# A change to a kernel

A Trainium2 kernel in raw Bass. Each change is traced through the code before it is run; then its result is given, and at the end why.

## The inputs

From the reference program:

~~~python
D_MODEL = 2048
BATCH = 1
SEQ = 512
DEPTH = 1
DEC_BATCH = 8
DEC_SEQ = 8
PAST_LEN = 512
PAGE_SIZE = 128
HEAD_DIM = 128
ATTN_HEADS = 8
DIL_GROUPS = ((128, 1), (512, 4), (2048, 16))
N_DIL = len(DIL_GROUPS)
ATTN_WIDTH = ATTN_HEADS * HEAD_DIM
QKV_WIDTH = N_DIL * ATTN_WIDTH
CHUNK = 128
GMLP_GROUPS = 8
GMLP_GROUP_DIM = 128
GMLP_WIDTH = GMLP_GROUPS * GMLP_GROUP_DIM
ROPE_THETA = 10000.0
LN_EPS = 1e-5
DN_ALPHA = float(2 * DEPTH) ** 0.25
DN_BETA = float(8 * DEPTH) ** -0.25
SPLIT_SIZES = (QKV_WIDTH, QKV_WIDTH, QKV_WIDTH, ATTN_WIDTH, GMLP_WIDTH, GMLP_WIDTH, GMLP_WIDTH, D_MODEL, D_MODEL)
SPLIT_POINTS = tuple(int(s) for s in np.cumsum(SPLIT_SIZES)[:-1])
IN_WIDTH = int(sum(SPLIT_SIZES))
kernel_name = "gated_dilated_attn_gmlp_deepnorm_step"
_drawn_inputs = setup_inputs
def setup_inputs(seed: int = 0) -> dict:
    key = jax.random.key(seed)
    ks = jax.random.split(key, 24)
    f32 = jnp.float32
    def nrm(k, shape, scale):
        return jax.random.normal(k, shape, f32) * scale
    inp = {}
    inp['x_prompt'] = nrm(ks[0], (BATCH, SEQ, D_MODEL), 1.0)
    inp['x_sample'] = nrm(ks[1], (DEC_BATCH, DEC_SEQ, D_MODEL), 1.0)
    for g, (win, _) in enumerate(DIL_GROUPS):
        keep = min(win, PAST_LEN)
        shp = (DEPTH, DEC_BATCH, keep, ATTN_HEADS, HEAD_DIM)
        inp['cache_k_w%d' % win] = nrm(ks[2 + 2 * g], shp, 1.0)
        inp['cache_v_w%d' % win] = nrm(ks[3 + 2 * g], shp, 1.0)
    inp['w_in'] = nrm(ks[8], (DEPTH, D_MODEL, IN_WIDTH), D_MODEL ** -0.5)
    inp['b_in'] = nrm(ks[9], (DEPTH, IN_WIDTH), 0.01)
    inp['w_s'] = nrm(ks[10], (DEPTH, GMLP_GROUPS, CHUNK, CHUNK), CHUNK ** -0.5)
    inp['b_s'] = 1.0 + nrm(ks[11], (DEPTH, GMLP_GROUPS, CHUNK), 0.1)
    inp['ln_v_g'] = 1.0 + nrm(ks[12], (DEPTH, GMLP_WIDTH), 0.05)
    inp['ln_v_b'] = nrm(ks[13], (DEPTH, GMLP_WIDTH), 0.02)
    inp['w_o_a'] = nrm(ks[14], (DEPTH, GMLP_WIDTH, D_MODEL), DN_BETA * GMLP_WIDTH ** -0.5)
    inp['w_o_b'] = nrm(ks[15], (DEPTH, ATTN_WIDTH, D_MODEL), DN_BETA * ATTN_WIDTH ** -0.5)
    inp['w_out'] = nrm(ks[16], (DEPTH, D_MODEL, D_MODEL), DN_BETA * D_MODEL ** -0.5)
    inp['ln_g'] = 1.0 + nrm(ks[17], (DEPTH, D_MODEL), 0.05)
    inp['ln_b'] = nrm(ks[18], (DEPTH, D_MODEL), 0.02)
    return inp
def setup_inputs(seed=0):
    import zlib
    import numpy as np
    out = dict(_drawn_inputs(seed))
    spreads = {}
    factors = {'cache_k_w128': 8.0,
     'cache_v_w128': 8.0,
     'cache_k_w512': 8.0,
     'cache_v_w512': 8.0,
     'cache_k_w2048': 8.0,
     'cache_v_w2048': 8.0,
     'b_in': 4.732,
     'b_s': 8.0,
     'ln_v_b': 2.754,
     'w_o_b': 3.869,
     'ln_b': 2.846}
    for name, (base, spread) in spreads.items():
        noise = np.random.default_rng([zlib.crc32(name.encode()), seed]).standard_normal(out[name].shape)
        drawn = base * np.exp(spread * noise) if base else spread * noise
        out[name] = __import__('jax').numpy.asarray(drawn.astype(out[name].dtype))
    for name, factor in factors.items():
        out[name] = (out[name] * factor).astype(out[name].dtype)
    return out
~~~

## The kernel

This version passes the check below. Parts that the changes do not touch are left out, as marked.

~~~python
from contextlib import ExitStack
import numpy as np
import concourse.bass as bass
from concourse import mybir
F32 = mybir.dt.float32
F32R = mybir.dt.float32r
ALU = mybir.AluOpType
ACT = mybir.ActivationFunctionType
P = 128
D = 2048
SEQ = 512
DEC_B = 8
# ... lines 13 to 15 left out
HALF = TOK // 2
# ... lines 17 to 19 left out
HK = KB // 2
# ... lines 21 to 35 left out
A11, A12, A22, A21, S1, S2, S3, S4 = 0, 1, 2, 3, 3, 4, 5, 6
OPERAND = (A11, A12, S2, S1, S3, A22, S4)
# ... lines 38 to 87 left out
def half_cols(h):
    return slice(h * (D // 2), (h + 1) * (D // 2))
def build(nc, x_t, x_res, near_k, ones_k, units_k, cache_v, w_in, bias_t, w_st, w8_t, b_s, ln_v_g, ln_v_b, w_o_a, w_o_b,
# ... lines 91 to 100 left out
    with ExitStack() as ctx:
        sem = lambda name: ctx.enter_context(nc.semaphore(name))
# ... lines 103 to 115 left out
        QUAD = 4 * HK * HALF
# ... lines 117 to 120 left out
        R = WT + 5 * 4096 + 6 * 4096
        R2 = WT + 3 * RING * 2048
        xh = [sb(f"xh{i}", [P, HK, HALF], X1 + i * QUAD, F32R) for i in range(7)]
        xl = [sb(f"xl{i}", [P, HK, HALF], X1 + (13 - i) * QUAD, F32R) for i in range(7)]
        xf = [sb(f"xf{i}", [P, HK, HALF], X1 + (13 - i) * QUAD) for i in range(7)]
        x_as = lambda i: xf[i][:]
# ... lines 127 to 134 left out
        xs = [sb(f"xs{i}", [P, HK, HALF], R + 3 * 1152 + 4608 + i * QUAD) for i in range(3)]
# ... lines 136 to 204 left out
        x_in = [sem(f"x_in{i}") for i in range(5)]
        x_sum, x_round, x_split = sem("x_sum"), sem("x_round"), sem("x_split")
# ... lines 207 to 231 left out
        merged, b_product = sem("merged"), sem("b_product")
        vn_in, lnv_in, tg_in, mix_in, mix_ready = sem("vn_in"), sem("lnv_in"), sem("tg_in"), sem("mix_in"), sem("mix_ready")
        v_var, v_sqrt, v_norm, gv_stored = sem("v_var"), sem("v_sqrt"), sem("v_norm"), sem("gv_stored")
        mixed_out, mixed_read = sem("mixed_out"), sem("mixed_read")
        y_mixed, y_ready, ya_round, ya_split = sem("y_mixed"), sem("y_ready"), sem("ya_round"), sem("ya_split")
        m_round, m_split = sem("m_round"), sem("m_split")
        out_read_acc, out_turned, out_read = sem("out_read_acc"), sem("out_turned"), sem("out_read")
        xn_in = [sem("xn_in0"), sem("xn_in1")]
        ln_in, o_var, o_sqrt = sem("ln_in"), sem("o_var"), sem("o_sqrt")
        o_norm_v, o_norm_p, o_stored = sem("o_norm_v"), sem("o_norm_p"), sem("o_stored")
        o_gained, o_centred = sem("o_gained"), sem("o_centred")
        o_scaled, o_stats = sem("o_scaled"), sem("o_stats")
        block = ctx.enter_context(nc.Block())
        ds = bass.ds
        def pair_cols(f, k):
            if k is None:
                return COL_VA + 2 * f * P, COL_VA + (2 * f + 1) * P
            first, second = ((0, COL_K), (COL_V, COL_V + WIDTH), (WIDTH, COL_K + WIDTH), (COL_V + 2 * WIDTH, COL_ZB),
                             (2 * WIDTH, COL_K + 2 * WIDTH), (COL_U, COL_ZA))[k]
            return first + f * P, second + f * P
        def heads(eng, head):
            head(0)
            with eng.Fori(1, 7) as f:
                head(f)
            head(7)
        def frames(frame):
            for h in range(HEADS):
                frame(h + 1, h % 2)
        def is_at(f, n):
            return isinstance(f, int) and f == n
        def gate_block(f, j):
            return 4 * (f - 1) + j
        @block.sync
        def _(sp):
            def half_of(w, half, col):
                return w[0, half * HK * P:(half + 1) * HK * P, ds(col, P)].rearrange("(k p) n -> p k n", p=P)
            sp.dma_start(xs[0][:, 0:4, :], x_t[A11][:, 0:4, :]).then_inc(x_in[0], 16)
            c1, c2 = pair_cols(0, None)
            sp.dma_start(buf_a[:], half_of(w_in, 0, c1)).then_inc(b_in[0], 16)
# ... lines 271 to 280 stand in the diff
                sp.wait_ge(b_sum, 4 * p)
                sp.dma_start(buf_a[:], half_of(w_in, 0, c1)).then_inc(b_in[0], 16)
                sp.wait_ge(b_split, PRODUCTS * p - 2)
                sp.dma_start(buf_b[:], half_of(w_in, 0, c2)).then_inc(b_in[1], 16)
                sp.wait_ge(b_split, PRODUCTS * p - 1)
                sp.dma_start(buf_c[:], half_of(w_in, 1, c1)).then_inc(b_in[2], 16)
                sp.wait_ge(b_split, PRODUCTS * p)
                sp.dma_start(buf_d[:], half_of(w_in, 1, c2)).then_inc(b_in[3], 16)
            for i in range(1, VA_PAIRS):
                load_pair(i, i, None)
            def head(f):
# ... lines 292 to 298 stand in the diff
                        sp.dma_start(xpre[:], x_t[A21]).then_inc(pre_in, 16)
            heads(sp, head)
            def load(q, src):
                if q < 2:
                    sp.wait_ge(b_split, PRODUCTS * PAIRS_ALL - 4)
                    sp.wait_ge(b_sum, 4 * PAIRS_ALL)
                elif q == 2:
                    sp.wait_ge(b_split, PRODUCTS * PAIRS_ALL - 2)
                else:
                    sp.wait_ge(w_split, q - RING + 1)
                sp.dma_start(raw[:, q % RING, :, :], src).then_inc(w_loaded[q % RING], 16)
            def quarter_of(w, k, col):
                return w[0, k * P:(k + QB) * P, ds(col, P)].rearrange("(k p) n -> p k n", p=P)
            def store_gate(n):
                sp.wait_ge(acc_read, n + 1)
                sp.dma_start(gate_d[n], gstage[:]).then_inc(g_stored, 16)
            def frame(f, par):
                for u in range(QUARTERS):
                    load(QUARTERS * (f - 1) + u,
                         quarter_of(w_in, QB * (u % 4), COL_GA + (gate_block(f, u // 4)) * P))
                    n = gate_block(f, u // 4) - 1
                    if u % 4 == 3 and n >= 0:
                        store_gate(n)
            frames(frame)
            def branch_block(q0, n, w_o):
                for v in range(2):
                    load(q0 + 2 * n + v, quarter_of(w_o, QB * v, n * P))
                if q0 == Q_B and n == 1:
                    store_gate(2 * KB - 1)
            def load_gate(n, g):
                if n >= 4:
                    sp.wait_ge(merged, n - 3)
                elif n == 0:
                    sp.wait_ge(y_done, HEADS)
                sp.wait_ge(g_stored, 16 * (g + 1))
                sp.dma_start(gbuf[:, n % 4, :], gate_d[g]).then_inc(gate_in[n % 4], 16)
            for n in range(16):
                branch_block(Q_B, n, w_o_b)
                if n > 1:
                    load_gate(n - 2, KB + n - 2)
            for n in range(16):
                branch_block(Q_A, n, w_o_a)
                load_gate(KB + n - 2, (KB + n - 2 + KB) % (2 * KB))
            load_gate(2 * KB - 2, KB - 2)
            load_gate(2 * KB - 1, KB - 1)
            for n in range(16):
                for u in range(4):
                    load(Q_OUT + 4 * n + u, quarter_of(w_out, QB * u, n * P))
            for by, n in ((o_norm_p, 0), (o_norm_v, 0), (o_norm_p, 1), (o_norm_v, 1), (o_norm_p, 2), (o_norm_p, 3),
                          (o_norm_v, 2), (o_norm_p, 4), (o_norm_v, 3), (o_norm_p, 5)):
                c, cols = n // 2 + (2 if by is o_norm_p else 0), half_cols(n % 2)
                rows = tile_rows(c)
                sp.wait_ge(by, n + 1)
                sp.dma_start(y_out[c, 0:rows, cols], res[0:rows, c, cols]).then_inc(o_stored, 16)
            sp.wait_ge(s_stored[0], 96 * HEADS)
            sp.wait_ge(v_stored[0], 16 * (VA_PAIRS + 2 * HEADS))
            sp.wait_ge(v_stored[1], 16 * (VA_PAIRS + HEADS))
            sp.wait_ge(gv_stored, 16)
            sp.wait_ge(o_stored, 160)
        @block.gpsimd
# ... lines 359 to 365 stand in the diff
                pool.wait_ge(item_read, item + 2)
                pool.dma_start(dst, vnat[buf][:]).then_inc(v_stored[buf], 16)
            pool.wait_ge(rest_zero, 2)
            for i in range(VA_PAIRS):
                for n in range(2):
                    if n == 0:
                        pool.wait_ge(acted, i + 1)
                    if i + n > 0:
                        pool.wait_ge(item_turned, 4 * i + 2 * n - 1)
                    pool.tensor_copy(vsort[:].rearrange("p c (r i) -> p c r i", r=4),
                                     stage[i % 2][:, n, 0:SEQ].rearrange("p (r c i) -> p c r i", r=4, c=4)
                                     ).then_inc(v_sorted, 1)
                for n in range(2):
                    store_natural(4 * i + 2 * n, n, vn_d[2 * i + n])
            def head(f):
                def store_stage(par, col, dst):
                    pool.dma_start(dst, stage[par][:, col, :]).then_inc(s_stored[par], 16)
                def store_qk(g):
                    pool.wait_ge(roped, 4 * (GROUPS * f + g + 1))
                    store_stage(0, 0, q_d[ds(f, 1), g].rearrange("o p t -> p (o t)"))
                    store_stage(0, 1, k_out[ds(f, 1), g].rearrange("o p t -> p (o t)"))
                def store_v(g, item, buf):
                    store_natural(item_no(f, item), buf, v_out[ds(f, 1), g].rearrange("o p c d -> p (o c) d"))
                store_qk(0)
                store_v(0, 0, 0)
                store_v(1, 2, 1)
                store_qk(1)
                pool.wait_ge(acted, VA_PAIRS + 3 * f + 1)
                store_stage(1, 1, zb_d[ds(f, 1)].rearrange("o p t -> p (o t)"))
                store_v(2, 5, 0)
                store_qk(2)
                pool.wait_ge(item_read, item_no(f, 8))
                for g in range(2):
                    pool.dma_start(qs_d[ds(f, 1), g].rearrange("o c s d -> s (o c) d"),
                                   qn[SAMP:P, g, :].rearrange("p (c d) -> p c d", d=32)).then_inc(q_stored, 16)
                if not is_at(f, 7):
                    store_product(f)
            def store_product(f):
# ... lines 404 to 433 left out
            def load_units(h, half):
                if 2 * h + half > 0:
                    pool.wait_ge(units_sum, 2 * h + half)
                pool.dma_start(units[:].rearrange("p b t d -> p (b t d)"), units_k[h, half]).then_inc(units_in, 16)
                for c in range(4):
                    pool.dma_start(qu[32 * c:32 * c + 32].rearrange("p b t d -> p (b t) d"),
                                   qs_d[h:h + 1, 1, c, 32 * half:32 * half + 32, :].broadcast_to([32, 32, 32])
# ... lines 441 to 519 left out
            residual(0)
            residual(1)
            pool.wait_ge(m_split, KB)
            pool.dma_start(lng[:], ln_g.broadcast_to([P, D])).then_inc(ln_in, 16)
            pool.dma_start(lnb[:], ln_b.broadcast_to([P, D])).then_inc(ln_in, 16)
            for n in range(2, 16):
                pool.wait_ge(out_read, 2 * n - 2)
                residual(n)
            for n in range(6):
                c, cols = 2 + n // 2, half_cols(n % 2)
                t = res[0:tile_rows(c), c, cols]
                pool.wait_ge(o_gained, n + 1)
                pool.tensor_tensor(t, t, lnb[0:tile_rows(c), cols], ALU.add).then_inc(o_norm_p, 1)
        def pairs(pair):
            for i in range(VA_PAIRS):
                pair(i, i, None, 7 * i, i % 2, ("va", i - 1, None) if i else None)
            def head(f):
                for k in range(HEAD_PAIRS):
                    prev = (("va", VA_PAIRS - 1, None) if is_at(f, 0) else ("uz", f - 1, None), ("qk", f, 0),
                            ("vv", f, None), ("qk", f, 1), ("vz", f, None), ("qk", f, 2))[k]
                    pair(pair_no(f, k), f, k, 7 * (VA_PAIRS + k), k % 2, prev)
            return head
        @block.tensor
        def _(pe):
            def product(p, j, r):
                bank = (bank_x, bank_y, bank_x, bank_w, bank_x, bank_z, bank_w)[j]
                pe.wait_ge(b_split, PRODUCTS * p + j + 1)
                if j == 0 and not is_at(p, 0):
                    pe.wait_ge(s_copied, 4 * p)
                if j == 1 and not is_at(p, 0):
                    pe.wait_ge(c_added, 4 * p - 3)
                if j == 2:
                    pe.wait_ge(s_copied, 4 * p + 1)
                if j == 3 and not is_at(p, 0):
                    pe.wait_ge(c_added, 4 * p)
                if j == 4:
                    pe.wait_ge(s_copied, 4 * p + 2)
                if j == 6:
# ... lines 558 to 565 stand in the diff
                                         stop=(k == HK - 1 and t == 2), skip_group_check=True)
                done.then_inc(b_used, 1)
            def turn_item(b, parts):
                for c, src in enumerate(parts):
                    rows = src.shape[-1]
                    done = pe.transpose(turn[0:rows, b, c * P:(c + 1) * P], src, ident[:])
                done.then_inc(item_turned, 1)
            def turn_block(n, b, prompt, samples):
                if not (isinstance(n, int) and n == 0):
                    pe.wait_ge(item_read, n)
                turn_item(b, prompt)
                turn_item(1 - b, [samples])
            def after(j, p, prev, par):
                kind, f, g = prev
                st = stage[1 - par]
                tiles = lambda col: [st[:, col, c * P:(c + 1) * P] for c in range(4)]
                if kind == "va" and j in (4, 5):
                    pe.wait_ge(v_sorted, 2 * f + j - 3)
                    turn_block(4 * f + 2 * (j - 4), 0, [vsort[:, c, :] for c in range(4)], st[:, j - 4, SEQ:TOK])
                if kind == "vv" and j in (1, 3):
                    pe.wait_ge(c_added, 4 * p - 1 + j // 3)
                    turn_block(item_no(f, j - 1), 0, tiles(j // 3), st[:, j // 3, SEQ:TOK])
                if kind == "vz" and j == 1:
                    pe.wait_ge(c_added, 4 * p - 1)
                    turn_block(item_no(f, 5), 1, tiles(0), st[:, 0, SEQ:TOK])
                if kind == "qk" and g > 0 and j == 5:
                    pe.wait_ge(roped, 4 * (GROUPS * f + g + 1))
                    pe.wait_ge(item_read, item_no(f, 4 if g == 1 else 7) - 1)
                    turn_item(0 if g == 1 else 1, [st[:, 0, SEQ - SAMP:TOK]])
            pe.wait_ge(tables_in, 32)
            def pair(p, f, k, r, par, prev):
                for j in range(PRODUCTS):
                    product(p, j, r)
                    if prev:
                        after(j, p, prev, par)
            heads(pe, pairs(pair))
            def quarter(q, moving, ks, p, n, first, last):
                if n == 0:
                    pe.wait_ge(w_split, q + 1)
                k = ks[n]
                for t, (w, low) in enumerate(((wh, False), (wh, True), (wl, False))):
                    for h in range(2):
                        done = pe.matmul(accv[p][:, h, :], w[:, q % RING, n, :], moving(k, h, low),
# ... lines 609 to 612 left out
            def x_of(k, h, low):
                return (xl if low else xh)[((A11, A21), (A12, A22))[k // HK][h]][:, k % HK, :]
            def turn_blocks(f, name, pairs_):
                n = TURN_NAMES.index(name)
                if n % 2 == 0:
                    if is_at(f, 1) and n == 0:
# ... lines 619 to 621 left out
                    if name == ("pt", 0, 0) and not is_at(f, 1):
# ... lines 623 to 626 left out
            def frame(f, par):
                def bank_free(name):
                    if not (is_at(f, 1) and name == "early"):
# ... lines 630 to 650 left out
                def prompt_scores(i):
                    bank_free(("qk", i))
                    cols = slice(i * P, (i + 1) * P)
# ... lines 654 to 687 left out
                for part in range(PARTS):
                    u, n = divmod(part, QB)
                    nb = gate_block(f, u // 4)
                    if n == 0 and u % 4 == 0:
                        if is_at(f, 1) and u < 8:
# ... lines 693 to 698 left out
                    for s in range(STEPS):
# ... lines 700 to 705 left out
                        for i in range(4):
                            if s == slot_turn_p(i):
                                pe.wait_ge(normed, 5 * (f - 1) + i + 1)
                                for half in range(2):
                                    turn_blocks(f, ("pt", i, half),
                                                [((n_ - 4 * half) * P, sc[:, n_ * P:(n_ + 1) * P], P, P)
                                                 for n_ in (range(4) if half == 0 else range(4, 6))])
# ... lines 713 to 741 left out
            def y_of(hi, lo):
                return lambda k, h, low: (lo if low else hi)[:, k, h * HALF:(h + 1) * HALF]
# ... lines 744 to 762 left out
            def out_turn(n):
                pe.wait_ge(out_read_acc, n + 1)
                src = ostage[:, n % 2, :]
                if n > 0:
                    pe.wait_ge(out_read, 2 * n)
                for c in range(4):
                    done = pe.transpose(turn[:, 0, c * P:(c + 1) * P], src[:, c * P:(c + 1) * P], ident[:])
                done.then_inc(out_turned, 1)
                pe.transpose(turn[0:SAMP, 1, 0:P], src[:, SEQ:TOK], ident[:]).then_inc(out_turned, 1)
            for n in range(16):
                for u in range(4):
                    if u == 0:
                        pe.wait_ge(merged, 31 + n) if n < 2 else pe.wait_ge(out_read_acc, n - 1)
                    for i in range(QB):
                        if n == 0:
                            pe.wait_ge(m_split, QB * u + i + 1)
                        quarter(Q_OUT + 4 * n + u, y_of(mh, ml), range(QB * u, QB * u + QB), n % 2, i, u == 0, u == 3)
                    if u == 1 and n > 0:
                        out_turn(n - 1)
            out_turn(15)
        @block.scalar
        def _(act):
            copy = lambda out, src: nc.scalar.activation(out, src, ACT.Copy)
            def round_product(p, j, r):
                if not (isinstance(p, int) and PRODUCTS * p + j < 3):
                    act.wait_ge(b_used, PRODUCTS * p + j - 2)
                if j in (0, 1, 6):
                    act.wait_ge(b_in[(0, 2)[j] if j < 2 else 3], 16 * (p + 1))
                else:
                    act.wait_ge(b_sum, 4 * p + (3, 1, 2, 4)[j - 2])
                copy(wph[(r + j) % 3][:], w_of[j][:]).then_inc(b_round, 1)
            act.wait_ge(x_in[0], 16)
            copy(xh[A11][:, 0:4, :], xs[0][:, 0:4, :]).then_inc(x_round, 1)
            act.wait_ge(x_in[1], 16)
            copy(xh[A11][:, 4:8, :], xs[0][:, 4:8, :]).then_inc(x_round, 1)
            round_product(0, 0, 0)
            act.wait_ge(x_in[2], 16)
            copy(xh[A12][:], xs[1][:]).then_inc(x_round, 1)
# ... lines 801 to 808 stand in the diff
            def natural(n, b, buf):
                evict(n, b, vnat[buf][:, 0:4, :], turn[:, b, :])
                evict(n + 1, 1 - b, vnat[buf][0:SAMP, 4, :], turn[0:SAMP, 1 - b, 0:P])
            def after(j, p, prev, par):
                kind, f, g = prev
                st = stage[1 - par]
                if kind == "va":
                    if j == 2:
                        act.wait_ge(c_added, 4 * p)
                        nc.scalar.activation(st[:], st[:], ACT.Gelu).then_inc(acted, 1)
                    if j in (5, 6):
                        if f > 0:
                            act.wait_ge(v_stored[j - 5], 16 * f)
                        natural(4 * f + 2 * (j - 5), 0, j - 5)
                if kind == "vv" and j in (2, 4):
                    act.wait_ge(v_stored[j // 4], 16 * (VA_PAIRS + (2 * f if j == 2 else f)))
                    natural(item_no(f, j - 2), 0, j // 4)
                if kind == "vz" and j == 2:
                    act.wait_ge(c_added, 4 * p)
                    nc.scalar.activation(st[:, 1, :], st[:, 1, :], ACT.Silu).then_inc(acted, 1)
                    act.wait_ge(v_stored[0], 16 * (VA_PAIRS + 2 * f + 1))
                    natural(item_no(f, 5), 1, 0)
                if kind == "uz" and j == 1:
                    act.wait_ge(c_added, 4 * p - 1)
                    nc.scalar.activation(st[:, 0, :], st[:, 0, :], ACT.Gelu).then_inc(acted, 1)
                if kind == "uz" and j == 2:
                    act.wait_ge(c_added, 4 * p)
                    nc.scalar.activation(st[:, 1, :], st[:, 1, :], ACT.Silu).then_inc(acted, 1)
                if kind == "qk" and g > 0 and j == 6:
                    n, b = item_no(f, 4 if g == 1 else 7), 0 if g == 1 else 1
                    if g == 1 and not is_at(f, 0):
                        act.wait_ge(q_stored, 32 * f)
                    evict(n, b, qn[SAMP:P, g - 1, :], turn[SAMP:P, b, 0:P])
            act.wait_ge(tables_in, 32)
            def pair(p, f, k, r, par, prev):
                b1, b2 = [bias[:, ds(c // P if isinstance(c, int) else pair_cols(0, k)[n] // P + f, 1)]
                          for n, c in enumerate(pair_cols(f, k))]
                last = is_at(f, 7) and k == HEAD_PAIRS - 1
# ... lines 847 to 851 left out
                for j in range(PRODUCTS):
                    if is_at(p, 0) and j < 5:
# ... lines 854 to 869 left out
            copy(xh[A21][:], xpre[:]).then_inc(pre_round, 1)
            def rounded(q):
# ... lines 872 to 876 left out
                copy(wh[:, q % RING, :, :], raw[:, q % RING, :, :]).then_inc(w_round, 1)
# ... lines 878 to 891 left out
            def frame(f, par):
                def turn_out(name):
# ... lines 894 to 896 left out
                    if name[0] == "pt":
                        i, half = name[1:]
                        if half == 0 and i > 0:
                            act.wait_ge(scored, signal_no(f, ("pv", i - 1)))
                        out, src = ((pt[:, 0:4 * P], turn[:, bank, :]) if half == 0
                                    else (pt[:, 4 * P:6 * P], turn[:, bank, 0:2 * P]))
                    elif name == ("pts", 0):
                        probs = turn[:, bank, :]
                        copy(psh[:, 0:SAMP], probs[:, 0:SAMP]).then_inc(ps_round, 1)
                        copy(by_class(psh), probs[:, SAMP:2 * SAMP].rearrange("p (k c) -> p c k", c=4)
# ... lines 907 to 911 left out
                    copy(out, src).then_inc(turn_read, 1)
                def round_values(b):
# ... lines 914 to 921 left out
                    copy(vh[b % 2][:], cache[:, slot, :, :]).then_inc(v_round, 1)
                for part in range(PARTS):
                    u, n = divmod(part, QB)
                    q = QUARTERS * (f - 1) + u
                    if n == 0:
                        ahead(q)
                        if u % 4 == 0 and not (is_at(f, 1) and u == 0):
# ... lines 929 to 969 left out
            def round_ya(g):
                act.wait_ge(y_ready, g + 1)
                copy(yah[:, g, :], ym[:]).then_inc(ya_round, 1)
# ... lines 973 to 977 left out
            for t in range(32):
# ... lines 979 to 982 left out
                elif n > 0:
                    act.wait_ge(merged, 16 + n)
                    copy(mh[:, n - 1, :], m[:, n - 1, :]).then_inc(m_round, 1)
# ... lines 986 to 993 left out
            for n in range(16):
                for u in range(4):
# ... lines 996 to 998 left out
                    if n == 0 and u == 0:
                        act.wait_ge(merged, 32)
                        copy(mh[:, 15, :], m[:, 15, :]).then_inc(m_round, 1)
# ... lines 1002 to 1013 left out
        def _(dve):
# ... lines 1015 to 1017 left out
                def mark(self, ins):
                    self.n += 1
                    ins.then_inc(vector_done, 1)
                def then(self, ins):
                    self.mark(ins)
                    self.wait()
                def wait(self):
                    dve.wait_ge(vector_done, self.n)
            links = Links()
            def low(out, src, hi):
                return v.tensor_tensor(out, src, hi.bitcast(F32), ALU.subtract)
            def split_product(p, j, r):
                dve.wait_ge(b_round, PRODUCTS * p + j + 1)
                ring = (r + j) % 3
                low(wpl[ring][:], w_of[j][:], wph[ring][:]).then_inc(b_split, 1)
            def sum_1(p):
                dve.wait_ge(b_in[0], 16 * (p + 1))
                dve.wait_ge(b_in[1], 16 * (p + 1))
                if not is_at(p, 0):
                    dve.wait_ge(b_split, PRODUCTS * p - 3)
                v.tensor_tensor(buf_e[:], buf_a[:], buf_b[:], ALU.add).then_inc(b_sum, 1)
            def sum_3(p):
                dve.wait_ge(b_in[3], 16 * (p + 1))
                dve.wait_ge(b_sum, 4 * p + 1)
                v.tensor_tensor(buf_b[:], buf_b[:], buf_d[:], ALU.add).then_inc(b_sum, 1)
            def sum_2(p):
                dve.wait_ge(b_split, PRODUCTS * p + 1)
                dve.wait_ge(b_sum, 4 * p + 2)
                v.tensor_tensor(buf_a[:], buf_a[:], buf_b[:], ALU.add).then_inc(b_sum, 1)
            def sum_4(p):
                dve.wait_ge(b_split, PRODUCTS * p + 2)
                dve.wait_ge(b_sum, 4 * p + 3)
                v.tensor_tensor(buf_c[:], buf_c[:], buf_a[:], ALU.add).then_inc(b_sum, 1)
            for piece in range(2):
                dve.wait_ge(x_round, piece + 1)
                ks = slice(4 * piece, 4 * piece + 4)
                low(xl[A11][:, ks, :], xs[0][:, ks, :], xh[A11][:, ks, :]).then_inc(x_split, 1)
            split_product(0, 0, 0)
# ... lines 1056 to 1077 stand in the diff
                v.tensor_tensor(stage[par][:, col, half * HALF:(half + 1) * HALF], w, s[:], ALU.add).then_inc(c_added, 1)
            def add_12(p, par):
                add(p, par, 4, bank_w, s2, 1, 0, PRODUCTS * p + 7, 4 * p + 2)
            def after(j, p, prev, par):
                kind, f, g = prev
                st = stage[1 - par]
                two = lambda t, rows: t[rows, :].rearrange("p (o t) -> p o t", o=1).broadcast_to([rows.stop - rows.start, 2, TOK])
                top_, bottom, whole = slice(0, 64), slice(64, P), slice(0, P)
                if kind == "qk":
                    done = 4 * (GROUPS * f + g)
                    if j == 1:
                        dve.wait_ge(c_added, 4 * p)
                        if not (is_at(f, 0) and g == 0):
                            dve.wait_ge(roped, done)
                        v.tensor_tensor(rot[top_], st[bottom], two(sin, bottom), ALU.mult).then_inc(roped, 1)
                    if j == 2:
                        v.tensor_tensor(rot[bottom], st[top_], two(sin, top_), ALU.mult).then_inc(roped, 1)
                    if j == 3:
                        dve.wait_ge(roped, done + 2)
                        v.tensor_tensor(st[:], st[:], two(cos, whole), ALU.mult).then_inc(roped, 1)
                    if j == 4:
                        dve.wait_ge(roped, done + 3)
                        v.tensor_tensor(st[:], st[:], rot[:], ALU.add).then_inc(roped, 1)
                if kind == "uz" and j == 3:
                    dve.wait_ge(acted, VA_PAIRS + 3 * f + 3)
                    v.tensor_tensor(st[:, 0, :], st[:, 0, :], st[:, 1, :], ALU.mult).then_inc(tg_done, 1)
            def stage_free(f, k):
                if k is None:
                    if f >= 2:
                        dve.wait_ge(item_turned, 4 * (f - 1))
                elif is_at(f, 0) and k < 2:
                    dve.wait_ge(item_turned, 4 * (VA_PAIRS - 1 + k))
                elif k == 0:
                    dve.wait_ge(s_stored[0], 96 * f)
                    dve.wait_ge(item_turned, item_no(f, 0))
                elif k == 1:
                    dve.wait_ge(s_stored[1], 32 * f)
                elif k == 2:
                    dve.wait_ge(s_stored[0], 96 * f + 32)
                elif k == 3:
                    dve.wait_ge(item_turned, item_no(f, 4))
                elif k == 4:
                    dve.wait_ge(s_stored[0], 96 * f + 64)
                    dve.wait_ge(item_turned, item_no(f, 5))
                else:
                    dve.wait_ge(s_stored[1], 32 * f + 16)
                    dve.wait_ge(item_turned, item_no(f, 7))
            def pair(p, f, k, r, par, prev):
                last = is_at(f, 7) and k == HEAD_PAIRS - 1
                for j in range(PRODUCTS):
                    if is_at(p, 0) and j < 5:
                        split_operand(j + 2)
# ... lines 1130 to 1136 stand in the diff
                        split_product(p + 1, j - 5, r + PRODUCTS)
                    if j == 0:
                        if prev:
                            add_12(p - 1, 1 - par)
                        sum_4(p)
                    if j == 2:
                        stage_free(f, k)
                        add(p, par, 1, bank_y, s1, 0, 0, PRODUCTS * p + 2, 4 * p + 1)
                    if prev:
                        after(j, p, prev, par)
                    if j == 4 and not last:
                        sum_1(p + 1)
                    if j == 6:
                        add(p, par, 3, bank_z, s1, 0, 1, PRODUCTS * p + 6, 4 * p + 4)
                        if not last:
                            sum_2(p + 1)
            def first_rope():
                dve.wait_ge(rope_in, 32)
            def pair_in(p, f, k, r, par, prev):
                if is_at(f, 0) and k == 1:
                    first_rope()
                pair(p, f, k, r, par, prev)
            heads(dve, pairs(pair_in))
            dve.wait_ge(pre_round, 1)
            dve.wait_ge(b_used, PRODUCTS * (PAIRS_ALL - 1) + 4)
            low(xl[A21][:], xpre[:], xh[A21][:]).then_inc(pre_split, 1)
            def split(q):
                dve.wait_ge(w_round, q + 1)
                if q < RING:
                    dve.wait_ge(b_split, PRODUCTS * PAIRS_ALL)
                low(wl[:, q % RING, :, :], raw[:, q % RING, :, :], wh[:, q % RING, :, :]).then_inc(w_split, 1)
            def ahead(q):
                split(q + LEAD)
            split(0)
            add_12(PAIRS_ALL - 1, 1)
            split(1)
            def frame(f, par):
                def spread_queries(par_, landed):
# ... lines 1175 to 1177 left out
                def far_ones(h, b):
# ... lines 1179 to 1188 left out
                    v.tensor_reduce(far_1[:, :, DEC_T * b:DEC_T * b + DEC_T],
                                    prod[:].rearrange("p j u (c d) -> p j (u c) d", d=32),
                                    mybir.AxisListType.X, ALU.add).then_inc(ones_sum, 1)
                def far_units(h, half):
                    dve.wait_ge(units_in, 80 * (2 * h + half + 1))
                    if half == 0 and h > 0:
                        dve.wait_ge(scored, signal_no(h, "far"))
                    links.then(v.tensor_tensor(qu[:], qu[:], units[:], ALU.mult))
                    v.tensor_reduce(far_2[:, 32 * half:32 * half + 32], qu[:].rearrange("p b t d -> p (b t) d"),
                                    mybir.AxisListType.X, ALU.add).then_inc(units_sum, 1)
# ... lines 1199 to 1204 left out
                def masked(out, scores, add_, top_):
                    return v.tensor_tensor_reduce(out, scores, add_, SCALE, MASKED, ALU.add, ALU.max, top_)
                for part in range(PARTS):
# ... lines 1208 to 1218 left out
                    for s in range(STEPS):
# ... lines 1220 to 1224 left out
                        for half in range(2):
                            if s == SLOT_UNITS[half]:
                                far_units(f - 1, half)
# ... lines 1228 to 1237 left out
                        for i in range(4):
# ... lines 1239 to 1253 left out
                            if s == slot_pv(i) + 1:
                                dve.wait_ge(scored, signal_no(f, ("pv", i)))
                                cols = slice(i * P, (i + 1) * P)
# ... lines 1257 to 1271 left out
                        if s == SLOT_PTS + 1:
# ... lines 1273 to 1277 left out
                            low(psl[:, 0:SAMP], probs[:, 0:SAMP], psh[:, 0:SAMP]).then_inc(ps_split, 1)
                            low(by_class(psl), probs[:, SAMP:2 * SAMP].rearrange("p (k c) -> p c k", c=4),
                                by_class(psh)).then_inc(ps_split, 1)
                            low(by_unit(psl), probs[:, 2 * SAMP:3 * SAMP].rearrange("p (b u r) -> p u b r", u=2, r=4),
                                by_unit(psh)).then_inc(ps_split, 1)
                        for b in range(DEC_B):
                            if s == SLOT_VS[b]:
                                dve.wait_ge(v_round, 8 * (f - 1) + b + 1)
                                low(vl[:, b % 4, :, :], cache[:, b % 4, :, :], vh[b % 2][:]).then_inc(v_split, 1)
# ... lines 1287 to 1289 left out
                        if s == 39:
# ... lines 1291 to 1294 left out
                            v.tensor_tensor(otmp[:], otmp[:], scp[:, 0:SAMP], ALU.add).then_inc(score_read, 1)
# ... lines 1296 to 1298 left out
            def split_yb(h0, h1, src):
                dve.wait_ge(yb_round, h1)
                low(ybl[:, h0:h1, :], src, ybh[:, h0:h1, :]).then_inc(yb_split, h1 - h0)
# ... lines 1302 to 1305 left out
            def normalise_v(c):
                rows = tile_rows(c)
                t = vn[0:rows, c, :]
                links.then(v.scalar_tensor_tensor(out=t, in0=t, scalar=vmv[0:rows, c, 0:1], in1=lnvg[0:rows, :],
                                                  op0=ALU.subtract, op1=ALU.mult))
                v.scalar_tensor_tensor(out=t, in0=t, scalar=vmv[0:rows, c, 1:2], in1=lnvb[0:rows, :],
                                       op0=ALU.mult, op1=ALU.add).then_inc(v_norm, 1)
            def mixed(g):
# ... lines 1314 to 1317 left out
                v.tensor_tensor(ym[:, 0:SEQ].rearrange("p (r c i) -> p r c i", r=4, c=4),
                                scp[:, 0:SEQ].rearrange("p (c r i) -> p r c i", c=4, r=4),
                                bs.rearrange("p o (i r) -> p r o i", r=4).broadcast_to([P, 4, 4, 32]),
                                ALU.add).then_inc(y_mixed, 1)
                v.tensor_tensor(ym[:, SEQ:TOK].rearrange("p (b t) -> p b t", b=DEC_B),
                                scp[:, SEQ:SEQ + SAMP].rearrange("p (b t) -> p b t", b=DEC_B),
                                bs[:, :, 0:DEC_T].broadcast_to([P, DEC_B, DEC_T]), ALU.add).then_inc(mixed_read, 1)
# ... lines 1325 to 1329 left out
            def split_ya(g):
                dve.wait_ge(ya_round, g + 1)
                low(yal[:, g, :], ym[:], yah[:, g, :]).then_inc(ya_split, 1)
            def merge(q0, n, count):
# ... lines 1334 to 1340 left out
                else:
# ... lines 1342 to 1344 left out
                    v.tensor_tensor(m[:, n, :], m[:, n, :], mtmp[:], ALU.add).then_inc(merged, 1)
            def split_m(n):
                dve.wait_ge(m_round, n + 1)
                low(ml[:, n, :], m[:, n, :], mh[:, n, :]).then_inc(m_split, 1)
            for t in range(32):
# ... lines 1350 to 1362 left out
                if t == 7:
# ... lines 1364 to 1368 left out
                    v.tensor_scalar(vmv[:, :, 1], vmv[:, :, 1], LN_EPS, None, ALU.add).then_inc(v_var, 1)
# ... lines 1370 to 1393 left out
            def residual(n):
                dve.wait_ge(xn_in[n % 2], 16 * (n // 2 + 1))
                for part, (rows, c0, c1) in enumerate(((P, 0, 4), (SAMP, 4, 5))):
                    dve.wait_ge(out_turned, 2 * n + part + 1)
                    v.scalar_tensor_tensor(out=res[0:rows, c0:c1, n * P:(n + 1) * P], in0=xn[0:rows, n % 2, c0:c1, :],
                                           scalar=ALPHA, in1=turn[0:rows, part, 0:(c1 - c0) * P]
                                           .rearrange("p (c d) -> p c d", d=P),
                                           op0=ALU.mult, op1=ALU.add).then_inc(out_read, 1)
# ... lines 1402 to 1427 left out
            v.tensor_scalar(rmv[:, :, 1], rmv[:, :, 1], LN_EPS, None, ALU.add).then_inc(o_var, 1)
# ... lines 1429 to 1438 left out
            def centred(n):
                c, cols = n // 2, half_cols(n % 2)
                t = res[0:P, c, cols]
                v.scalar_tensor_tensor(out=t, in0=t, scalar=rmv[:, c, 0:1], in1=lng[:, cols],
                                       op0=ALU.subtract, op1=ALU.mult).then_inc(o_centred, 1)
            def scaled(n):
# ... lines 1445 to 1447 left out
                v.scalar_tensor_tensor(out=t, in0=t, scalar=rmv[:, c, 1:2], in1=lnb[:, cols],
                                       op0=ALU.mult, op1=ALU.add).then_inc(o_norm_v, 1)
# ... lines 1450 to 1478 left out
def laid_out(x):
# ... lines 1480 to 1482 left out
    x_t = np.stack([turned[k, :, :, h].transpose(1, 0, 2) for k, h in ((0, 0), (1, 0), (1, 1), (0, 1))])
# ... lines 1484 to 1503 left out
    return dict(x_t=x_t, x_res=x_res, near_k=near_k, ones_k=ones_k, units_k=units_k, cache_v=cache_v, w_in=x["w_in"], bias_t=bias_t,
# ... lines 1505 to 1532 left out
~~~

## The check

Each version is built for the chip and then run in the instruction-level simulator with its race detector on. The run must end, and the outputs must be finite and agree with the reference within bounds. A version can fail by a data race, a semaphore race, a deadlock, NaN or inf, wrong values, a read of memory that it has not written, or a refusal by the build. The simulator fills memory that was never written with NaN and refuses most reads of bytes that still belong to an earlier tile.

## Change 1, to the kernel above

~~~diff
--- before.py
+++ after.py
@@ -271,10 +271,12 @@
             sp.dma_start(xs[0][:, 4:8, :], x_t[A11][:, 4:8, :]).then_inc(x_in[1], 16)
             sp.dma_start(xs[1][:], x_t[A12]).then_inc(x_in[2], 16)
             sp.dma_start(buf_c[:], half_of(w_in, 1, c1)).then_inc(b_in[2], 16)
-            sp.dma_start(xs[2][:], x_t[A21]).then_inc(x_in[3], 16)
-            sp.dma_start(x_as(A22), x_t[A22]).then_inc(x_in[4], 16)
             sp.dma_start(buf_b[:], half_of(w_in, 0, c2)).then_inc(b_in[1], 16)
             sp.dma_start(buf_d[:], half_of(w_in, 1, c2)).then_inc(b_in[3], 16)
+            for half in range(2):
+                ks = slice(4 * half, 4 * half + 4)
+                sp.dma_start(xs[2][:, ks, :], x_t[A21][:, ks, :]).then_inc(x_in[3 + half], 16)
+                sp.dma_start(x_as(A22)[:, ks, :], x_t[A22][:, ks, :]).then_inc(x_in[3 + half], 16)
             def load_pair(p, f, k):
                 c1, c2 = pair_cols(f, k)
                 sp.wait_ge(b_split, PRODUCTS * p - 4)
@@ -292,7 +294,7 @@
                 for k in range(HEAD_PAIRS):
                     load_pair(pair_no(f, k), f, k)
                     if is_at(f, 0) and k == 0:
-                        sp.wait_ge(x_sum, 4)
+                        sp.wait_ge(x_sum, 7)
                         sp.dma_start(cos[:], c_cos).then_inc(rope_in, 16)
                         sp.dma_start(sin[:], c_sin).then_inc(rope_in, 16)
                     if is_at(f, 7) and k == 0:
@@ -359,7 +361,7 @@
         def _(pool):
             pool.dma_start(ident[:], c_id).then_inc(tables_in, 16)
             pool.dma_start(bias[:], bias_t).then_inc(tables_in, 16)
-            pool.wait_ge(x_sum, 4)
+            pool.wait_ge(x_sum, 7)
             pool.memset(vnat[0][SAMP:P, 4, :], 0.0).then_inc(rest_zero, 1)
             pool.memset(vnat[1][SAMP:P, 4, :], 0.0).then_inc(rest_zero, 1)
             def store_natural(item, buf, dst):
@@ -558,8 +560,8 @@
                     pe.wait_ge(c_added, 4 * p + 2)
                 ring, x = (r + j) % 3, OPERAND[j]
                 for k in range(HK):
-                    if is_at(p, 0) and k in ((0, 4) if j == 0 else (0,)):
-                        pe.wait_ge(x_split, j + 1 + (j > 0 or k == 4))
+                    if is_at(p, 0) and k in ((0, 4) if j in (0, 2) else (0,)):
+                        pe.wait_ge(x_split, j + 1 + (j > 0) + (j > 2) + (j in (0, 2) and k == 4))
                     for t, (w, a) in enumerate(((wph, xh), (wph, xl), (wpl, xh))):
                         done = pe.matmul(bank, w[ring][:, k, :], a[x][:, k, :],
                                          start=(j in (0, 1, 3, 5) and k == 0 and t == 0),
@@ -801,8 +803,14 @@
             round_product(0, 1, 0)
             def round_operand(j):
                 i = OPERAND[j]
-                act.wait_ge(x_sum, {S2: 2, S1: 1, S3: 4, A22: 1, S4: 3}[i])
-                copy(xh[i][:], x_as(i)).then_inc(x_round, 1)
+                if i == S2:
+                    for half in range(2):
+                        ks = slice(4 * half, 4 * half + 4)
+                        act.wait_ge(x_sum, 3 + half)
+                        copy(xh[i][:, ks, :], x_as(i)[:, ks, :]).then_inc(x_round, 1)
+                else:
+                    act.wait_ge(x_sum, {S1: 2, S3: 7, A22: 2, S4: 6}[i])
+                    copy(xh[i][:], x_as(i)).then_inc(x_round, 1)
             def evict(n, b, out, src):
                 act.wait_ge(item_turned, n + 1)
                 copy(out, src).then_inc(item_read, 1)
@@ -1056,22 +1064,33 @@
             dve.wait_ge(x_round, 3)
             low(xl[A12][:], xs[1][:], xh[A12][:]).then_inc(x_split, 1)
             split_product(0, 1, 0)
-            dve.wait_ge(x_in[3], 16)
-            dve.wait_ge(x_in[4], 16)
-            v.tensor_tensor(x_as(S1), xs[2][:], x_as(A22), ALU.subtract).then_inc(x_sum, 1)
-            dve.wait_ge(x_sum, 1)
-            v.tensor_tensor(x_as(S2), x_as(S1), xs[0][:], ALU.subtract).then_inc(x_sum, 1)
             sum_1(0)
             sum_3(0)
             sum_2(0)
-            dve.wait_ge(x_sum, 2)
-            v.tensor_tensor(x_as(S4), xs[1][:], x_as(S2), ALU.add).then_inc(x_sum, 1)
-            v.tensor_tensor(x_as(S3), xs[0][:], xs[2][:], ALU.subtract).then_inc(x_sum, 1)
-            dve.wait_ge(x_sum, 4)
+            for half in range(2):
+                ks = slice(4 * half, 4 * half + 4)
+                dve.wait_ge(x_in[3 + half], 32)
+                v.tensor_tensor(x_as(S1)[:, ks, :], xs[2][:, ks, :], x_as(A22)[:, ks, :], ALU.subtract).then_inc(x_sum, 1)
+            for half in range(2):
+                ks = slice(4 * half, 4 * half + 4)
+                dve.wait_ge(x_sum, 1 + half)
+                v.tensor_tensor(x_as(S2)[:, ks, :], x_as(S1)[:, ks, :], xs[0][:, ks, :], ALU.subtract).then_inc(x_sum, 1)
             def split_operand(j):
                 i = OPERAND[j]
-                dve.wait_ge(x_round, j + 2)
-                low(xl[i][:], x_as(i), xh[i][:]).then_inc(x_split, 1)
+                if i == S2:
+                    split_product(0, 2, 0)
+                    for half in range(2):
+                        ks = slice(4 * half, 4 * half + 4)
+                        dve.wait_ge(x_sum, 3 + half)
+                        v.tensor_tensor(x_as(S4)[:, ks, :], xs[1][:, ks, :], x_as(S2)[:, ks, :], ALU.add).then_inc(x_sum, 1)
+                        dve.wait_ge(x_sum, 5 + half)
+                        dve.wait_ge(x_round, 4 + half)
+                        low(xl[i][:, ks, :], x_as(i)[:, ks, :], xh[i][:, ks, :]).then_inc(x_split, 1)
+                    v.tensor_tensor(x_as(S3), xs[0][:], xs[2][:], ALU.subtract).then_inc(x_sum, 1)
+                    dve.wait_ge(x_sum, 7)
+                else:
+                    dve.wait_ge(x_round, j + 3)
+                    low(xl[i][:], x_as(i), xh[i][:]).then_inc(x_split, 1)
             def add(p, par, n, w, s, col, half, used, copied):
                 dve.wait_ge(b_used, used)
                 dve.wait_ge(s_copied, copied)
@@ -1130,7 +1149,8 @@
                     if j == 5:
                         add(p, par, 2, bank_w, s3, 1, 1, PRODUCTS * p + 4, 4 * p + 3)
                     if j < 5:
-                        split_product(p, j + 2, r)
+                        if not (is_at(p, 0) and j == 0):
+                            split_product(p, j + 2, r)
                     elif not last:
                         if j == 6:
                             sum_3(p + 1)
~~~

### Trace

1. The diff, hunk by hunk.
 - sync, start: the loads of `xs[2]` and `x_as(A22)` become halves, moved behind `buf_b` and `buf_d`; `x_in[3]` and `x_in[4]` now belong to halves.
 - sync, head 0: the `cos`/`sin` loads wait on `x_sum` 7 instead of 4.
 - gpsimd: the `vnat` memsets wait on `x_sum` 7.
 - tensor: `x_split` thresholds for pair 0, with a second wait at k = 4 for j = 2.
 - scalar: `round_operand` does S2 in halves; other `x_sum` thresholds change.
 - vector prologue: S1 and S2 in halves, after the three weight sums; S4 and S3 leave the prologue.
 - vector `split_operand`: S2 now carries `split_product(0, 2, 0)`, S4, the halved split and S3.
 - vector `pair`: the old call for p = 0, j = 0 is skipped.

2. Loads. `ks` is 0:4, then 4:8, and HK is 8 as the existing A11 halves cover it. Half 0 puts 16 + 16 on `x_in[3]`; half 1 puts 16 + 16 on `x_in[4]`. The reader has `dve.wait_ge(x_in[3 + half], 32)`. Can partial counts of two DMAs meet this wait early? The Trainium skill's DMA page warns of that for a threshold below the sum of what is in flight. Here 32 is the whole sum, so both transfers have landed. No wait precedes these DMAs on the queue, so moving the `buf_b` and `buf_d` loads cannot form a cycle. The operands are slices of the earlier ones, in SBUF and DRAM.

3. `x_sum` by hand, all from the vector engine: S1 halves 1, 2; S2 halves 3, 4; S4 halves 5, 6; S3 7. In total 7, matching the new waits of 7. Scalar thresholds: S2 at 3 and 4, S1 at 2, A22 at 2 (its bytes were covered by the two 32-waits before S1), S4 at 6, S3 at 7. Those of S1 and S4 name the last half of the operand.

4. `x_round` by hand: A11 gives 1 and 2, A12 gives 3, S2 gives 4 and 5, S1 6, S3 7, A22 8, S4 9. The vector engine waits `4 + half` for S2, and `j + 3` otherwise: j = 3 gives 6, j = 4 gives 7, j = 5 gives 8, j = 6 gives 9. These agree. The calls of `round_operand` are in left-out lines; the unchanged rest of the body implies ascending j, as the old `j + 2` threshold needed.

5. `x_split` by hand: A11 1, 2; A12 3; S2 4, 5; S1 6; S3 7; A22 8; S4 9. The tensor formula: j = 0 gives 1 and, at k = 4, 2. j = 1 gives 2 + 1 = 3. j = 2 gives 4 and, at k = 4, 5. j = 3 gives 4 + 1 + 1 = 6. j = 4 gives 7, j = 5 gives 8, j = 6 gives 9. The first-half matmuls of j = 2 touch only k 0..3 of `xh[S2]` and `xl[S2]`, which the first split and the round behind it wrote.

6. In-place hazard. `xl[i]` and `xf[i]` both sit at `X1 + (13 - i) * QUAD`, so `low(xl[i]...)` overwrites `x_as(i)`. S4 is `xs[1] + x_as(S2)`. Could the S2 split destroy the half before S4 reads it? The code waits `x_sum, 5 + half` after the S4 half and before the split: 5 for half 0, 6 for half 1. The scalar read is closed by `x_round, 4 + half`. The half-1 S4 reads another half from the one already split. The write of S2 before its read is closed by `x_sum, 3 + half`.
 S1 has the same question: S2 reads `x_as(S1)` and the S1 split overwrites it. `dve.wait_ge(x_sum, 3 + half)` reached 4, so both S2 reads are complete; scalar's read is closed by `x_round` 6. A22 is read by S1 only, complete at 2, and its split waits for round 8. The splits of S3 and S4 come after `dve.wait_ge(x_sum, 7)`. S2's own read of S1 waits `1 + half`: 1, then 2, the right halves.

7. Source buffers. `xs[0]` was ordered for the vector engine by `x_round` 1 and 2, `xs[1]` by `x_round` 3, `xs[2]` by the two 32-waits. S3 is now the last reader of `xs[0]` and `xs[2]`, and S4 the last but one operation reading `xs[1]`. The `cos`/`sin` loads and the `vnat` memsets wait for 7, so S3 has completed before those writers.

8. Weight side. `sum_1(0)`, `sum_3(0)`, `sum_2(0)` run after `split_product(0, 1, 0)`, where `b_split` is 2; `sum_2` needs 1 and `b_sum` 2. They no longer stand behind the x loads and depend only on `b_in`. Then `b_sum` is 3. Scalar's `round_product(0, 2)` needs `b_sum` 3 and, since 2 < 3, no `b_used`. The vector's `split_product(0, 2, 0)` waits `b_round` 3.
 Could that be a cycle? Scalar must pass `round_operand(2)`, needing `x_sum` 3 and 4, which vector issued in the prologue. If scalar rounds the product first instead, it needs only `b_sum` 3. Either way `b_round` 3 arrives. Vector then needs `x_round` 4 and 5, which need nothing from S4 or S3. Scalar's wait for 7 at j = 4 follows all this, and vector reaches 7 without a tensor increment. No cycle.
 The ring index is (0 + 2) % 3 = 2 as before, and the guard `not (is_at(p, 0) and j == 0)` removes exactly one call, so `b_split` totals stay at seven per pair.

9. Lost implications. Formerly `b_split` 3 implied that S3 was done, and so did `x_split` 4; now both can precede it. Who relied on that? `load_pair(1)` waits `b_split` 3 for `buf_a`, but also `b_sum` 4. `sum_4(0)` comes after `split_operand(2)` and its wait for 7. Vector's first `add`, into `stage`, is at j = 2, later still.
 Scalar copies out of the banks stand in left-out lines. A copy after `round_operand(4)` is behind `x_sum` 7 as it was behind 4. The copy of product 0 could in the old code already run after `x_sum` 2 and before S3, if it stands earlier than that call. Its exact address is not printed, and no printed line shows it over `xs`.

10. Legality. The new vector operands are fp32 SBUF tensors all starting at partition 0, so the two-input quadrant hazard of the Trainium skill's VectorE page does not arise. Rounded outputs stay written by `copy` and `low` into the same F32R tensors. Later pairs keep their waits, and `pre_split` reuses index 3 with its own unchanged waits.

11. Weighing. All three renumbered counters agree at every threshold, and the halves cover whole operands. The riskiest new access is the S2 split in place over the half that S4 reads; `dve.wait_ge(x_sum, 5 + half)` closes it. The residue is the unseen scalar lines and addresses of step 9. The forecast is a pass.

Verdict before the run: it passes the check (chance of passing: 91 in 100).

### Result

The version passed the check. It also gave the right result on a Trainium2 chip.

## Why change 1 passed

A near version failed with a data race:

~~~text
RaceCondition: Single-core race (core 0)
READ(xf4_70) without proper synchronization with prior op WRITE(xl4_63) which is DVE instruction #13, but this READ is only synchronized with DVE instructions through #12.
Prior Instruction I-19698 : DVE TensorTensor wait:S[x_round]>=4 out=[dt.float32r@xl4_63_set:[[2304, 128], [1, 1152]]] in=[dt.float32@xf4_70_set:[[2304, 128], [1, 1152]], dt.float32@xh4_56_set:[[2304, 128], [1, 1152]]] op=AluOpType.subtract  update:S[x_split]++1
[cut]
~~~

From that version to this one:

~~~diff
--- before.py
+++ after.py
@@ -295,5 +295,5 @@
                     load_pair(pair_no(f, k), f, k)
                     if is_at(f, 0) and k == 0:
-                        sp.wait_ge(x_sum, 6)
+                        sp.wait_ge(x_sum, 7)
                         sp.dma_start(cos[:], c_cos).then_inc(rope_in, 16)
                         sp.dma_start(sin[:], c_sin).then_inc(rope_in, 16)
@@ -362,5 +362,5 @@
             pool.dma_start(ident[:], c_id).then_inc(tables_in, 16)
             pool.dma_start(bias[:], bias_t).then_inc(tables_in, 16)
-            pool.wait_ge(x_sum, 6)
+            pool.wait_ge(x_sum, 7)
             pool.memset(vnat[0][SAMP:P, 4, :], 0.0).then_inc(rest_zero, 1)
             pool.memset(vnat[1][SAMP:P, 4, :], 0.0).then_inc(rest_zero, 1)
@@ -810,5 +810,5 @@
                         copy(xh[i][:, ks, :], x_as(i)[:, ks, :]).then_inc(x_round, 1)
                 else:
-                    act.wait_ge(x_sum, {S1: 2, S3: 5, A22: 2, S4: 6}[i])
+                    act.wait_ge(x_sum, {S1: 2, S3: 7, A22: 2, S4: 6}[i])
                     copy(xh[i][:], x_as(i)).then_inc(x_round, 1)
             def evict(n, b, out, src):
@@ -1079,14 +1079,14 @@
                 i = OPERAND[j]
                 if i == S2:
+                    split_product(0, 2, 0)
                     for half in range(2):
                         ks = slice(4 * half, 4 * half + 4)
+                        dve.wait_ge(x_sum, 3 + half)
+                        v.tensor_tensor(x_as(S4)[:, ks, :], xs[1][:, ks, :], x_as(S2)[:, ks, :], ALU.add).then_inc(x_sum, 1)
+                        dve.wait_ge(x_sum, 5 + half)
                         dve.wait_ge(x_round, 4 + half)
                         low(xl[i][:, ks, :], x_as(i)[:, ks, :], xh[i][:, ks, :]).then_inc(x_split, 1)
-                        if half == 0:
-                            split_product(0, 2, 0)
-                    dve.wait_ge(x_sum, 4)
                     v.tensor_tensor(x_as(S3), xs[0][:], xs[2][:], ALU.subtract).then_inc(x_sum, 1)
-                    v.tensor_tensor(x_as(S4), xs[1][:], x_as(S2), ALU.add).then_inc(x_sum, 1)
-                    dve.wait_ge(x_sum, 6)
+                    dve.wait_ge(x_sum, 7)
                 else:
                     dve.wait_ge(x_round, j + 3)
~~~

`xl[i]` and `xf[i]` share the address `X1 + (13 - i) * QUAD`, so the split of S2 overwrites the operand that S4 still has to read. This is the easiest place to break. The code keeps it right by computing each S4 half first, then `dve.wait_ge(x_sum, 5 + half)`, then the `low` of that half. Scalar's read of the same half is closed by `dve.wait_ge(x_round, 4 + half)`.

The near version split both halves first and computed `x_as(S4)` whole afterwards, behind `dve.wait_ge(x_sum, 4)`. That counter does not count splits. The message names a read of `xf4_70` against the write of `xl4_63` that waits `x_round` at 4: the first-half split of S2, index 4. The reader's instruction is not printed; it is likely the whole S4 add, the only later read of those bytes through `xf4`. A wait on `x_split` alone would have ordered the pair, but those bytes would then hold the low part instead of S2 (not run).

The deciding rule is aliasing plus order, from the code. The Trainium skill's VectorE page adds that queue order on that engine does not make a read after a write safe without a semaphore.

The trace in hindsight. The forecast was right, and step 6 decided it: it found the in-place overlap and the `5 + half` wait. Three side remarks are false. Step 7: "S4 the last but one operation reading `xs[1]`"; the second S4 half is its last reader, since S3 reads only `xs[0]` and `xs[2]`. Step 8: the sums "depend only on `b_in`"; `sum_2(0)` also waits `b_split` 1 and `b_sum` 2, and `sum_3(0)` waits `b_sum` 1. Step 8 again: that the sums "no longer stand behind the x loads" holds only for the loads of A21 and A22; in the vector queue they still follow the waits for `x_round` 1 to 3, and so the loads on `x_in[0]` to `x_in[2]`. None of these changes the result. The counts to 7 for `x_sum` and 9 for `x_round` and `x_split` recount correctly. Step 4 rested on unseen call order, step 9 on unseen scalar copies; the simulator and chip passes turn up no fault in either.

To carry over. When a split writes its low part over its own source and operand sums are moved around it, list every remaining reader of that source and check that each has completed before the overwrite, half by half.
